# A change to a kernel

A Trainium2 kernel in raw Bass. Each change is traced through the code before it is run; then its result is given, and at the end why.

## The inputs

From the reference program:

~~~python
D_MODEL = 2048
BATCH = 1
SEQ = 256
DEPTH = 1
CHUNK = 64
HEAD_DIM = 64
A_Q_HEADS = D_MODEL // 2 // HEAD_DIM
A_KV_HEADS = A_Q_HEADS // 8
A_GROUP = A_Q_HEADS // A_KV_HEADS
A_WINDOW = 128
A_WINDOW_CHUNKS = A_WINDOW // CHUNK
B_HEADS = D_MODEL // 2 // HEAD_DIM
B_LEFT_CHUNKS = 8
B_REL_CLIP = 256
T5_BUCKETS = 32
T5_MAX_DIST = 128
D_FF = -(-8 * D_MODEL // (3 * 256)) * 256
A_QW = A_Q_HEADS * HEAD_DIM
A_KVW = A_KV_HEADS * HEAD_DIM
B_W = B_HEADS * HEAD_DIM
IN_COLS = A_QW + 2 * A_KVW + 3 * B_W + 2 * D_MODEL
EPS = 1e-6
NEG = -1e30
kernel_name = 'hybrid_swa_sink_chunk_relbias_block'
_drawn_inputs = setup_inputs
def setup_inputs(seed: int = 0) -> dict:
    key = jax.random.key(seed)
    ks = jax.random.split(key, 17)
    def nrm(k, shape, scale):
        return jax.random.normal(k, shape, jnp.float32) * scale
    return {
        'x': nrm(ks[0], (BATCH, SEQ, D_MODEL), 1.0),
        'norm_mix_g': 1.0 + nrm(ks[1], (DEPTH, D_MODEL), 0.02),
        'w_in': nrm(ks[2], (DEPTH, D_MODEL, IN_COLS), D_MODEL ** -0.5),
        'q_norm_a': 1.0 + nrm(ks[3], (DEPTH, HEAD_DIM), 0.02),
        'k_norm_a': 1.0 + nrm(ks[4], (DEPTH, HEAD_DIM), 0.02),
        'sink_a': nrm(ks[5], (DEPTH, A_Q_HEADS), 1.0),
        't5_bias': nrm(ks[6], (T5_BUCKETS, A_Q_HEADS), 0.3),
        'q_norm_b': 1.0 + nrm(ks[7], (DEPTH, HEAD_DIM), 0.02),
        'k_norm_b': 1.0 + nrm(ks[8], (DEPTH, HEAD_DIM), 0.02),
        'rel_bias_b': nrm(ks[9], (DEPTH, B_HEADS, 2 * B_REL_CLIP + 1), 0.3),
        'w_branch_a': nrm(ks[10], (DEPTH, A_QW, D_MODEL), A_QW ** -0.5),
        'w_branch_b': nrm(ks[11], (DEPTH, B_W, D_MODEL), B_W ** -0.5),
        'w_out': nrm(ks[12], (DEPTH, D_MODEL, D_MODEL), D_MODEL ** -0.5),
        'norm_ffn_g': 1.0 + nrm(ks[13], (DEPTH, D_MODEL), 0.02),
        'w_ffn_gate': nrm(ks[14], (DEPTH, D_MODEL, D_FF), D_MODEL ** -0.5),
        'w_ffn_up': nrm(ks[15], (DEPTH, D_MODEL, D_FF), D_MODEL ** -0.5),
        'w_ffn_down': nrm(ks[16], (DEPTH, D_FF, D_MODEL), D_FF ** -0.5),
    }
def setup_inputs(seed=0):
    import zlib
    import numpy as np
    out = dict(_drawn_inputs(seed))
    spreads = {}
    factors = {'norm_mix_g': 8.0,
     'q_norm_a': 8.0,
     'k_norm_a': 8.0,
     'sink_a': 8.0,
     'q_norm_b': 8.0,
     'k_norm_b': 8.0,
     'norm_ffn_g': 3.788}
    for name, (base, spread) in spreads.items():
        noise = np.random.default_rng([zlib.crc32(name.encode()), seed]).standard_normal(out[name].shape)
        drawn = base * np.exp(spread * noise) if base else spread * noise
        out[name] = __import__('jax').numpy.asarray(drawn.astype(out[name].dtype))
    for name, factor in factors.items():
        out[name] = (out[name] * factor).astype(out[name].dtype)
    return out
~~~

## The kernel

This version passes the check below. Parts that the changes do not touch are left out, as marked.

~~~python
from contextlib import ExitStack
import numpy as np
import concourse.bass as bass
from concourse import mybir
F32 = mybir.dt.float32
F32R = mybir.dt.float32r
ACT = mybir.ActivationFunctionType
ALU = mybir.AluOpType
AX = mybir.AxisListType
P = 128
COLS = 512
GROUP = COLS // P
HD = 64
PIECE_KT = 2
CHUNK_KT = 4
RAW_SLOTS = 4
SPLIT_SLOTS = 4
BIAS_SLOTS = 4
FF_BLOCKS = 4
UNIT_KT = 4
UNIT = UNIT_KT * COLS
HI_SLOTS = 4
LO_SLOTS = 3
QUAD_SLOTS = 6
EPS = 1e-6
NEG = -1e30
REL = 384
SPINS = (6, 6, 12, 4)
ORIGIN = 255
class Job:
    def __init__(self, kind, n, weight, row0, col0, cols, kts, lhs, kt0, pair):
        self.kind = kind
        self.n = n
        self.first = n == 0
        self.weight, self.row0, self.col0, self.cols = weight, row0, col0, cols
        self.kts, self.pieces = kts, kts // PIECE_KT
        self.lhs, self.kt0 = lhs, kt0
        self.pair = pair
        self.piece0 = 0
        self.off = 0
        self.set = None
        self.slot = 0
        self.done = 0
        self.prev = self.before = None
# ... lines 45 to 56 left out
        j.before = stepped(a.before, b.before, i, False)
# ... lines 58 to 63 left out
    def job(kind, n, weight, row0, col0, cols, kts, lhs, kt0, pair=None):
        if pair is None:
            pair = turn[0]
            turn[0] ^= 1
        jobs.append(Job(kind, n, weight, row0, col0, cols, kts, lhs, kt0, pair))
        return jobs[-1]
# ... lines 70 to 96 left out
        j.before = last_of.get(j.pair)
# ... lines 98 to 100 left out
            sets += 1
    at = 0
    for start, width, count in loops:
        segments.append(jobs[at:start])
        segments.append((jobs[start:start + width], jobs[start + width:start + 2 * width], count))
        at = start + width * count
    segments.append(jobs[at:])
    return jobs, segments
class Unit:
    def __init__(self, panel, name, raw, kt0):
        self.panel, self.name, self.raw, self.kt0 = panel, name, raw, kt0
        self.index = self.hi = self.lo = 0
class Panel:
    def __init__(self, n, kind, col, kts, prev):
        self.n, self.kind, self.col, self.kts, self.prev = n, kind, col, kts, prev
        self.block = self.block_slot = self.row = self.down = 0
        self.unit, self.order = {}, []
        self.slot, self.landed = {}, {}
    def add_unit(self, name, raw, kt0):
        self.unit[name] = Unit(self, name, raw, kt0)
    def add_products(self):
        for name, raw in (("M1", "11"), ("M5", "11"), ("M6", "11"), ("M2", "21"), ("M7", "12"), ("M3", "22"),
                          ("M4", "21")):
            self.add_unit(name, raw, 0)
        rest = self.kts // UNIT_KT - 2
        for half in range(2):
            for i in range(rest):
                name = f"N{2 * half + i}"
                self.add_unit(name, name, (2 + i) * UNIT_KT)
    def index(self, *names):
        return max(self.unit[name].index for name in names if name in self.unit)
    @property
    def a_done(self):
        return self.index("M2", "N0", "N1")
    @property
    def b_done(self):
        return self.index("M4", "N0", "N1")
    @property
    def c_done(self):
        return self.index("M3", "N2", "N3")
class Load:
    def __init__(self, panel, name, half, kt0):
        self.panel, self.name, self.half, self.kt0 = panel, name, half, kt0
        self.slot, self.freed = 0, None
FIRST_ORDER = ("O0", "M1", "O1", "M5", "O2", "M6", "O3", "M2", "M7", "N0", "M3", "N1", "M4")
ORDER = ("M1", "N2-", "M5", "N3-", "M6", "M2", "M7", "N0", "M3", "N1", "M4")
SHORT_ORDER = ("M1", "N2-", "M5", "N3-", "M6", "M2", "M7", "M3", "N0", "M4")
def plan_panels(kt, ff_cols, d_cols, first_index):
    last_out = Panel(-1, "out", d_cols - 1, kt, None)
    for i in range(kt // UNIT_KT):
        last_out.add_unit(f"O{i}", f"O{i}", i * UNIT_KT)
    panels = []
    def panel(kind, col, kts):
        panels.append(Panel(len(panels), kind, col, kts, panels[-1] if panels else None))
        panels[-1].add_products()
        return panels[-1]
    down = 0
    for block, ff in enumerate(range(0, ff_cols, FF_BLOCKS)):
        k = min(FF_BLOCKS, ff_cols - ff)
        for i in range(k):
            p = panel("gu", ff + i, kt)
            p.block, p.block_slot = block, i
        for m in range(d_cols // 2):
            p = panel("down", m, k * GROUP)
            p.block, p.row, p.down = block, ff * GROUP, down
            down += 1
    index = first_index
    for p in panels:
        short = p.kind == "down" and p.col == 0 and p.kts < kt
        for name in SHORT_ORDER if short else ORDER if p.n else FIRST_ORDER:
            owner = p.prev if name[-1] == "-" else last_out if name[0] == "O" else p
            if name[0:2] in owner.unit:
                p.order.append(owner.unit[name[0:2]])
        if p is panels[-1]:
            p.order += [p.unit[name] for name in ("N2", "N3") if name in p.unit]
        for u in p.order:
            u.index = index
            index += 1
    return last_out, panels
def plan_splits(units, first_out, pieces):
    hi = [first_out, pieces - 2, pieces, None]
    lo = [first_out, pieces - 2, pieces]
    for u in units:
        if u.panel.n == 1 and hi[-1] is None:
            hi[-1] = pieces
        u.hi = min((i for i in range(HI_SLOTS) if hi[i] is not None), key=lambda i: hi[i])
        u.lo = min(range(LO_SLOTS), key=lambda i: lo[i])
        u.hi_after, u.lo_after = hi[u.hi], lo[u.lo]
        hi[u.hi] = lo[u.lo] = u.index + 1
def plan_loads(units, first_free):
    loads, held, count = [], [None] * QUAD_SLOTS, [0] * QUAD_SLOTS
    needs = {"M1": ("11",), "M5": ("12",), "M6": ("22",), "M2": ("21",)}
    where = {"11": (0, 0), "12": (1, 0), "21": (0, UNIT_KT), "22": (1, UNIT_KT)}
    for u in units:
# ... lines 195 to 200 left out
    def last_use(load):
        p = load.panel
        return {"11": lambda: p.unit["M4"].index - 0.5, "12": lambda: p.unit["M7"].index,
                "22": lambda: p.index("M3", "M7"), "21": lambda: p.unit["M4"].index}.get(
                    load.name, lambda: p.unit[load.name].index)()
    for load in loads:
# ... lines 207 to 212 left out
        load.panel.slot[load.name] = slot
        load.panel.landed[load.name] = 16 * count[slot]
    return loads
def build(nc, x, norm_mix_g, w_in, q_norm_a, k_norm_a, sink_a, t5_bias, q_norm_b, k_norm_b, rel_bias_b,
          w_branch_a, w_branch_b, w_out, norm_ffn_g, w_ffn_gate, w_ffn_up, w_ffn_down, onehot, out):
    _, S, D = x.shape
    T = S // P
    KT = D // P
    NB = D // COLS
    QA, QB = w_branch_a.shape[1], w_branch_b.shape[1]
    KVA = (w_in.shape[2] - QA - 3 * QB - 2 * D) // 2
    HA = QA // HD
    KVH = KVA // HD
    PAIRS = QA // P
    NATT = 2 * PAIRS
    NH = COLS // HD
    NG = 2 * KT + 4
    HP = P // 2
    assert T == 2 and KVA == P and QA == QB and HA == t5_bias.shape[1] and S == 4 * HD
    jobs, segments = plan(D, QA, KVA, QB)
    PIECES = jobs[-1].piece0 + jobs[-1].pieces
    last_out, panels = plan_panels(KT, w_ffn_gate.shape[2] // COLS, NB, PIECES)
    units = [u for panel in panels for u in panel.order]
    loads = plan_loads(units, [PIECES - 2 * RAW_SLOTS + 2 * slot + 2 for slot in range(RAW_SLOTS)] + [0, 1])
    SETS = 2 + max(j.set for j in jobs if j.set is not None)
    FIRST_OUT = next(j.piece0 for j in jobs if j.kind == "out")
# ... lines 239 to 242 left out
    with ExitStack() as ctx:
        top = [nc.sbuf_base + (-nc.sbuf_base) % 64]
        def take(nbytes):
            offset = top[0]
            top[0] += nbytes + (-nbytes) % 32
            return offset
        def at(name, shape, dt, offset):
            return nc.alloc_sbuf_tensor_at(name, shape, dt, offset=offset)
        def sb(name, shape, dt=F32):
            return at(name, shape, dt, take(int(np.prod(shape[1:])) * 4))
        def sem(name):
            return ctx.enter_context(nc.semaphore(name))
# ... lines 255 to 319 left out
        x_rs = sb("x_rs", [P, T])
        h_ss = sb("h_ss", [P, T, NB])
        h_sum = sb("h_sum", [P, T])
        h_ms = sb("h_ms", [P, T])
        h_rs = sb("h_rs", [P, T])
# ... lines 325 to 335 left out
        table = nc.dram_tensor("bias_table_a", [HA, REL], F32, kind="Internal").ap()
        bank = [ctx.enter_context(nc.psum_tensor(f"bank{i}", [P, COLS], F32)) for i in range(8)]
        S_BANK, T_BANK = 4, 6
# ... lines 339 to 360 left out
        x_rs_ready = sem("x_rs_ready")
        h_ss_ready = sem("h_ss_ready")
        h_sum_ready = sem("h_sum_ready")
        h_rs_ready = sem("h_rs_ready")
        x_turned = sem("x_turned")
# ... lines 366 to 397 left out
        sum_ready = sem("sum_ready")
# ... lines 399 to 427 left out
        def evacuated(j):
            return {"qk": lambda: (heads_ready, j.set + 1), "kv": lambda: (heads_ready, j.set + 1),
                    "v": lambda: (v_ready, j.n + 1), "ga": lambda: (ga_ready, j.n + 1),
                    "gb": lambda: (gb_open, T * (j.n + 1)), "ba": lambda: (branch_a_gated, T * (j.n + 1)),
                    "bb": lambda: (branch_b_gated, T * (j.n + 1)), "out": lambda: (h_ready, j.n + 1)}[j.kind]()
        def staged_for(j):
            return {"qk": lambda: (heads_normed, j.set + 1), "kv": lambda: (heads_normed, j.set + 1),
                    "bb": lambda: (merged, j.n + 1), "out": lambda: (h_ready, j.n + 1)}[j.kind]()
        def set_read(j):
            return {"qk": lambda: (qk_ready, T * (j.set + 1)), "kv": lambda: (qk_ready, T * (j.set + 1)),
                    "bb": lambda: (mT_ready, T * (j.n + 1)), "out": lambda: (scaled_ready, j.n + 1)}[j.kind]()
        def columns(j):
            return bass.ds(j.n * COLS, COLS) if not isinstance(j.n, int) else slice(j.n * COLS, (j.n + 1) * COLS)
        def columns_of(n):
            return slice(n * COLS, (n + 1) * COLS)
        def downs_before(panel):
            return len([p for p in panels if p.kind == "down" and p.n < panel.n])
        def hidden_turned(panel):
            return T * panel.col - panel.block - (panel.block_slot > 0)
        def groups(n):
            return bass.ds(n * GROUP, GROUP) if not isinstance(n, int) else slice(n * GROUP, (n + 1) * GROUP)
        def tokens(t):
            return slice(t * P, (t + 1) * P)
        def by_group(tile):
            return tile.rearrange("p (k s) -> p k s", k=GROUP)
        def scores_of(tile, e, t):
            return tile[:, e, 0:2 * P] if t else tile[:, e, 2 * P:3 * P]
        def att_step(j, k, ahead):
            a = j.piece0 + k - ATT_PIECE0 - ahead
            return a if a >= 0 and isinstance(j.off, int) else -1
        def run(engine, do_job):
            for segment in segments:
                if isinstance(segment, list):
                    for j in segment:
                        do_job(j)
                else:
                    first, second, count = segment
                    with engine.Fori(0, count) as i:
                        for a, b in zip(first, second):
                            do_job(stepped(a, b, i))
        def sums(panel, name):
            return {"P": 3 * panel.n + 1, "R": 3 * panel.n + 2, "Z": 3 * panel.n + 3}[name]
        def a_bank(panel):
            return bank[0]
        def b_bank(panel):
            return bank[1]
        def c_bank(panel):
            return bank[2 + 2 * ((panel.n + 1) % 2)]
        def e_bank(panel):
            return bank[3 + 2 * ((panel.n + 1) % 2)]
        block = ctx.enter_context(nc.Block())
        @block.sync
        def _(sp):
            x_view = x[0].rearrange("(t p) d -> p t d", p=P)
            out_view = out[0].rearrange("(t p) d -> p t d", p=P)
            def load_chunk(j, q):
                c = j.piece0 // 2 + q
                slot = c % RAW_SLOTS
                if c >= RAW_SLOTS:
                    sp.wait_ge(lo_ready, 2 * (c - RAW_SLOTS) + 2 + j.off)
                w = weights[j.weight]
                rows = slice(j.row0 + q * CHUNK_KT * P, j.row0 + (q + 1) * CHUNK_KT * P)
                src = w[0, rows, bass.ds(j.col0, j.cols)].rearrange("(k p) n -> p k n", p=P)
                dst = raw[:, slot, 0:CHUNK_KT * j.cols].rearrange("p (k n) -> p k n", n=j.cols)
                sp.dma_start(dst, src).then_inc(landed[slot], 16)
            def load_first(j, k):
                width = PIECE_KT * P
                cs = slice(k * width, (k + 1) * width)
                sp.dma_start(x_rows[:, :, cs], x_view[:, :, cs]).then_inc(x_landed[k], 16)
                src = weights[j.weight][0, cs, bass.ds(j.col0, j.cols)].rearrange("(k p) n -> p k n", p=P)
                dst = raw[:, k // 2, k % 2 * PIECE_KT * COLS:(k % 2 + 1) * PIECE_KT * COLS]
                sp.dma_start(dst.rearrange("p (k n) -> p k n", n=COLS), src).then_inc(first_landed[k], 16)
# ... lines 500 to 557 left out
            last_gu = [panel for panel in panels if panel.kind == "gu"][-1]
            sp.wait_ge(piece_used, last_gu.index("M3", "M7") + 1)
            sp.wait_ge(out_added0, 16 * (last.down - last.col))
            sp.wait_ge(out_added1, 16 * (last.down - last.col))
# ... lines 562 to 571 left out
        def _(pool):
            steps = [0]
            def in_order(ins):
                steps[0] += 1
                ins.then_inc(pool_step, 1)
                pool.wait_ge(pool_step, steps[0])
# ... lines 578 to 588 left out
            def rsqrt(dst, mean, sums, n, width, ready):
                in_order(nc.gpsimd.tensor_scalar(mean, sums, 1.0 / n, EPS, ALU.mult, ALU.add))
                nc.gpsimd.tensor_tensor(dst, mean, minus_half[:, 0:width], ALU.pow).then_inc(ready, 1)
            pool.wait_ge(x_ss_ready, T)
# ... lines 593 to 602 left out
            def store_h(n):
                cs = columns_of(n)
                pool.wait_ge(h_ready, n + 1)
                pool.dma_start(out_view[:, :, cs], h[:, :, cs]).then_inc(h_stored, 16)
            for n in range(NB - 1):
                store_h(n)
            def sum_q(panel):
                pool.wait_ge(quad_landed[panel.slot["22"]], panel.landed["22"])
                pool.wait_ge(sum_ready, sums(panel, "P"))
                pool.dma_start(quad[panel.slot["12"]][:], quad[panel.slot["22"]][:],
                               accum_op=ALU.add).then_inc(q_summed, 16)
            def add_out(panel, half):
                evacuated, added = ((evacuated0, out_added0), (evacuated1, out_added1))[half]
                cs = slice((2 * panel.col + half) * COLS, (2 * panel.col + half + 1) * COLS)
                pool.wait_ge(evacuated, T * (panel.down + 1))
                pool.dma_start(out_view[:, :, cs], evac[:], accum_op=ALU.add).then_inc(added, 16)
            for panel in panels:
                sum_q(panel)
                if panel.n == 0:
                    store_h(NB - 1)
                    pool.wait_ge(h_sum_ready, 1)
                    rsqrt(h_rs[:], h_ms[:], h_sum[:], D, T, h_rs_ready)
                    pool.wait_ge(h_stored, 16 * NB)
                if panel.prev is not None and panel.prev.kind == "down":
                    add_out(panel.prev, 0)
                    add_out(panel.prev, 1)
        @block.scalar
        def _(act):
            A = nc.scalar.activation
            def split_hi(j, k):
                p = j.piece0 + k
                c = p // 2
                if j.prev is None:
                    act.wait_ge(first_landed[p], 16)
                else:
                    act.wait_ge(landed[c % RAW_SLOTS], 16 * (c // RAW_SLOTS) + 2 * j.off)
                if p >= SPLIT_SLOTS:
                    act.wait_ge(piece_used, p - SPLIT_SLOTS + 1 + j.off)
                w = PIECE_KT * j.cols
                A(w_hi[:, p % SPLIT_SLOTS, 0:w], raw[:, c % RAW_SLOTS, (p % 2) * w:(p % 2 + 1) * w],
                  ACT.Copy).then_inc(hi_ready, 1)
            def out_of_psum(j, dst, cols, func=ACT.Copy, scale=x_rs):
                for t in range(T):
                    ins = A(dst(t), bank[2 * j.pair + t][:, cols], func, scale=scale[:, t:t + 1])
                return ins
            def gained_to_hi(i):
                act.wait_ge(x_turned, i + 1)
                for c in range(2):
                    kt = 2 * i + c
                    ins = A(xT_hi[:, kt, :], bank[4 + i % 4][:, c * S:(c + 1) * S], ACT.Copy, scale=g_col[:, kt:kt + 1])
                ins.then_inc(x_hi_ready, 1)
            def scaled_to_hi(n):
                act.wait_ge(scaled_ready, n + 1)
                ts = 1 if n == 0 else T
                A(xT_hi[:, groups(n), :].rearrange("p k (t s) -> p t k s", t=T)[:, 0:ts],
                  staged[:].rearrange("p t (k s) -> p t k s", k=GROUP)[:, 0:ts], ACT.Copy).then_inc(scaled_hi, 1)
            def turned_to_hi(j, dst, at_group):
                act.wait_ge(turned, j.set + 1)
                for t in range(T):
                    A(dst[:, groups(at_group), tokens(t)], bank[T_BANK + t][:].rearrange("p (k s) -> p k s", k=GROUP),
                      ACT.Copy).then_inc(rows_hi, 1)
# ... lines 664 to 681 left out
            def follow(j, k):
# ... lines 683 to 702 left out
                if j.kind == "gb" and k == 3:
                    act.wait_ge(ga_ready, NB)
                    if not j.first:
                        act.wait_ge(merged, j.n)
# ... lines 707 to 712 left out
                if j.kind == "out" and k == 4:
                    act.wait_ge(h_ready, j.n + 1)
                    if j.n:
                        act.wait_ge(h_ss_ready, T * j.n)
                    for t in range(T):
                        A(side_b[:, t, :], h[:, t, columns(j)], ACT.Square,
                          accum_out=h_ss[:, t, j.n:j.n + 1]).then_inc(h_ss_ready, 1)
                if j.kind == "out" and k == 6:
                    scaled_to_hi(j.n)
# ... lines 722 to 726 left out
            def exp_scores(i):
                s = i % 2
                act.wait_ge(top_ready, i + 1)
                for e in range(2):
                    for t in range(T):
                        v = scores_of(prob[:, s], e, t)
                        q = 2 * e + t
                        A(v, v, ACT.Exp, bias=minus_top[:, s, q:q + 1],
                          accum_out=row_sum[:, s, q:q + 1]).then_inc(exp_ready, 1)
                A(sink_exp[:, s, :], sink_gap[:, s, :], ACT.Exp).then_inc(exp_ready, 1)
            def copy_probT(i):
                act.wait_ge(prob_turned, i + 1)
                A(probT[:, i % 2, 0, :], bank[T_BANK][:, 0:3 * P], ACT.Copy).then_inc(probT_ready0, 1)
            def split_o(i):
                act.wait_ge(o_summed, i + 1)
                A(oT_hi[:, (i % 2) * PAIRS + i // 2, :], bank[T_BANK][:, 0:S], ACT.Copy).then_inc(o_hi, 1)
# ... lines 743 to 765 left out
            def unit_hi(u):
                panel, slot = u.panel, u.panel.slot[u.raw]
                if u.name in ("M5", "M6", "M4"):
                    act.wait_ge(sum_ready, sums(panel, {"M5": "P", "M6": "R", "M4": "Z"}[u.name]))
                elif u.name == "M7":
                    act.wait_ge(q_summed, 16 * (panel.n + 1))
                else:
                    act.wait_ge(quad_landed[slot], panel.landed[u.raw])
                act.wait_ge(piece_used, u.hi_after)
                if u.hi == HI_SLOTS - 1:
                    act.wait_ge(xT_ready, KT // PIECE_KT + NB)
                A(u_hi[u.hi][:], quad[slot][:], ACT.Copy).then_inc(hi_ready, 1)
            def gate_opened(panel, t):
                if t == 0:
                    act.wait_ge(a_summed, panel.n + 1)
                    if panel.col == 0:
                        act.wait_ge(h_rs_ready, 1)
                    else:
                        act.wait_ge(turned, SETS + panel.col)
                    if panel.block and panel.block_slot == 0:
                        act.wait_ge(out_added1, 16 * downs_before(panel))
                else:
                    act.wait_ge(piece_used, panel.b_done + 1)
                A(side_a[:, t, :], (a_bank, b_bank)[t](panel)[:], ACT.Sigmoid, scale=h_rs[:, t:t + 1]).then_inc(gate_open, 1)
# ... lines 790 to 800 left out
                    act.wait_ge(piece_used, panel.b_done + 1)
                else:
                    act.wait_ge(a_summed, panel.n + 1)
                which = ((a_bank, b_bank), (c_bank, e_bank))[half][t]
                A(evac[:, t, :], which(panel)[:], ACT.Copy).then_inc((evacuated0, evacuated1)[half], 1)
            def copy_m5(panel):
                act.wait_ge(piece_used, panel.unit["M5"].index + 1)
                if panel.n:
                    act.wait_ge(e_seeded, panel.n)
                A(m5, by_group(e_bank(panel)[:]), ACT.Copy).then_inc(m5_copied, 1)
            def copy_m1(panel):
                act.wait_ge(piece_used, panel.unit["M1"].index + 1)
                before = panel.prev
                if before is None:
                    act.wait_ge(h_ready, NB - 1)
                elif before.kind == "gu":
                    act.wait_ge(gate_ready, T * (before.col + 1))
                else:
                    act.wait_ge(evacuated0, T * (before.down + 1))
                A(b_bank(panel)[:], a_bank(panel)[:], ACT.Copy).then_inc(m1_copied, 1)
            def hidden_hi(panel):
                act.wait_ge(turned, SETS + panel.col + 1)
                if panel.block_slot == 0:
                    if panel.block:
                        act.wait_ge(fs_ready, panel.block)
                    A(f21, by_group(bank[T_BANK + 1][:]), ACT.Copy).then_inc(f21_ready, 1)
                for t in range(1 if panel.block_slot == 0 else T):
                    A(fT_hi[:, groups(panel.block_slot), tokens(t)], by_group(bank[T_BANK + t][:]),
                      ACT.Copy).then_inc(rows_hi, 1)
            def forms_hi(panel):
                act.wait_ge(fs_summed, panel.block + 1)
                A(fs_hi[:], fs[:], ACT.Copy).then_inc(fs_hi_ready, 1)
            def squares_of(n):
                act.wait_ge(h_ready, n + 1)
                for t in range(T):
                    A(side_b[:, t, :], h[:, t, columns_of(n)], ACT.Square,
                      accum_out=h_ss[:, t, n:n + 1]).then_inc(h_ss_ready, 1)
            def first_unit(u):
                panel = panels[0]
                if u.name == "M6":
                    copy_m1(panel)
                if u.name == "M7":
                    copy_m5(panel)
                unit_hi(u)
                if u.name == "O1":
                    squares_of(NB - 2)
                if u.name == "O2":
                    scaled_to_hi(NB - 2)
                if u.name == "M7":
                    squares_of(NB - 1)
                if u.name == "M3":
                    scaled_to_hi(NB - 1)
            def next_unit(panel, u):
                before = panel.prev
                if u.name == "M6":
                    copy_m1(panel)
                if u.name == "M7":
                    copy_m5(panel)
                unit_hi(u)
                own = u.panel is panel
                if before.kind == "gu":
                    if u.name == "N2" and not own:
                        gate_opened(before, 0)
                    if u.name == "M5":
                        gate_opened(before, 1)
                    if u.name == "N1" or u.name == "M3" and "N1" not in panel.unit:
                        hidden_hi(before)
                    if u.name == "M4" and before.block_slot == 1:
                        forms_hi(before)
                else:
                    if u.name == "N2" and not own:
                        evacuate(before, 0, 0)
                    if u.name == "M5":
                        evacuate(before, 0, 1)
                    if u.name == "M4":
                        evacuate(before, 1, 0)
                        evacuate(before, 1, 1)
            for u in panels[0].order:
                first_unit(u)
            for panel in panels[1:]:
                for u in panel.order:
                    next_unit(panel, u)
        @block.vector
        def _(dve):
            V = nc.vector
            steps = [0]
            def in_order(ins):
                steps[0] += 1
                ins.then_inc(dve_step, 1)
                dve.wait_ge(dve_step, steps[0])
            def split_lo(j, k):
                p = j.piece0 + k
                dve.wait_ge(hi_ready, p + 1 + j.off)
                w = PIECE_KT * j.cols
                V.tensor_tensor(w_lo[:, p % SPLIT_SLOTS, 0:w],
                                raw[:, p // 2 % RAW_SLOTS, (p % 2) * w:(p % 2 + 1) * w],
                                w_hi[:, p % SPLIT_SLOTS, 0:w].bitcast(F32), ALU.subtract).then_inc(lo_ready, 1)
            def gained_to_lo(i):
                dve.wait_ge(x_hi_ready, i + 1)
                for c in range(2):
                    kt = 2 * i + c
                    ins = V.scalar_tensor_tensor(xT_lo[:, kt, :], bank[4 + i % 4][:, c * S:(c + 1) * S],
                                                 g_col[:, kt:kt + 1], xT_hi[:, kt, :].bitcast(F32),
                                                 ALU.mult, ALU.subtract)
                ins.then_inc(xT_ready, 1)
            def scale_h(n, sets):
                dve.wait_ge(turned, sets)
                if n:
                    dve.wait_ge(xT_ready, KT // PIECE_KT + n)
                g0 = KT + n * GROUP
                for t in range(T):
                    ins = V.tensor_tensor(by_group(staged[:, t, :]), by_group(bank[T_BANK + t][:]),
                                          g_col[:, g0:g0 + GROUP, None].to_broadcast([P, GROUP, P]), ALU.mult)
                ins.then_inc(scaled_ready, 1)
            def scaled_to_lo(n):
                dve.wait_ge(scaled_hi, n + 1)
                turn = "p k (t s) -> p t k s"
                ts = 1 if n == 0 else T
                V.tensor_tensor(xT_lo[:, groups(n), :].rearrange(turn, t=T)[:, 0:ts],
                                staged[:].rearrange("p t (k s) -> p t k s", k=GROUP)[:, 0:ts],
                                xT_hi[:, groups(n), :].bitcast(F32).rearrange(turn, t=T)[:, 0:ts],
                                ALU.subtract).then_inc(xT_ready, 1)
            def turned_to_lo(dst_hi, dst_lo, at_group, sets_before, ready):
                for t in range(T):
                    dve.wait_ge(rows_hi, T * sets_before + t + 1)
                    V.tensor_tensor(dst_lo[:, groups(at_group), tokens(t)],
                                    bank[T_BANK + t][:].rearrange("p (k s) -> p k s", k=GROUP),
                                    dst_hi[:, groups(at_group), tokens(t)].bitcast(F32),
                                    ALU.subtract).then_inc(ready, 1)
            def head_view(tile, nh):
                return tile[:, :, 0:nh * HD].rearrange("p t (h d) -> p t h d", d=HD)
            def add_to_h(j, ready):
                for t in range(T):
                    ins = V.tensor_tensor(h[:, t, columns(j)], bank[2 * j.pair + t][:], h[:, t, columns(j)], ALU.add)
                ins.then_inc(ready, 1)
            def follow(j, k):
                if k == 3 and j.kind in ("ba", "bb", "out"):
                    dve.wait_ge(piece_used, j.piece0 + j.pieces + j.off)
                if j.kind in ("qk", "kv"):
                    nh = NH if j.kind == "qk" else KVH
                    heads = head_view(side_a, nh)
                    if k == 3:
                        dve.wait_ge(heads_ready, j.set + 1)
                        in_order(V.tensor_tensor(head_view(side_b, nh), heads, heads, ALU.mult))
                        if j.set:
                            dve.wait_ge(q_rs_ready, j.set)
                        V.tensor_reduce(q_ss[:, 0:T * nh], head_view(side_b, nh), AX.X, ALU.add)\
                            .then_inc(q_ss_ready, 1)
                    if k == 4:
# ... lines 950 to 967 left out
                if j.kind == "bb" and k == 3:
# ... lines 969 to 973 left out
                    dve.wait_ge(turned, j.set)
                    V.tensor_tensor(staged[:], side_a[:], side_b[:], ALU.add).then_inc(merged, 1)
                if j.kind == "bb" and k == 5:
                    turned_to_lo(mT_hi, mT_lo, j.n, j.n, mT_ready)
                if j.kind == "out":
# ... lines 979 to 983 left out
                    if k == 6:
# ... lines 985 to 988 left out
                        if j.n == 1:
                            V.tensor_tensor(by_group(xs[:, 0, :]), x21, by_group(staged[:, 1, :]), ALU.subtract)
                            in_order(V.scalar_tensor_tensor(xs[:, 1, :], xs[:, 2, :], -1.0, staged[:, 1, :],
                                                            ALU.mult, ALU.subtract))
                            V.tensor_tensor(xs[:, 3, :], xs[:, 1, :], staged[:, 0, :], ALU.add).then_inc(xs_summed, 1)
                    if k == 7 and j.n == 1:
                        dve.wait_ge(xs_hi_ready, 1)
                        V.tensor_tensor(xs_lo[:], xs[:], xs_hi[:].bitcast(F32), ALU.subtract).then_inc(xs_ready, 1)
            def softmax_top(i):
# ... lines 998 to 1004 left out
                for e in range(2):
                    for t in range(T):
# ... lines 1007 to 1010 left out
                        ins = V.tensor_tensor_reduce(out=scores_of(prob[:, s], e, t), in0=scores, in1=tile, scale=1.0,
                                                     scalar=start, op0=ALU.add, op1=ALU.max,
                                                     accum_out=top_logit[:, s, q:q + 1])
                ins.then_inc(scores_read, 1)
# ... lines 1015 to 1022 left out
            def softmax_scale(i):
                s = i % 2
                dve.wait_ge(exp_ready, 5 * (i + 1))
                in_order(V.tensor_tensor(denom[:, s, :], row_sum[:, s, :], sink_exp[:, s, :], ALU.add))
                in_order(V.reciprocal(inv[:, s, :], denom[:, s, :]))
                for e in range(2):
                    for t in range(T):
                        v = scores_of(prob[:, s], e, t)
                        V.tensor_scalar(v, v, inv[:, s, 2 * e + t:2 * e + t + 1], None, ALU.mult)\
                            .then_inc(prob_ready, 1)
            def copy_probT(i):
                dve.wait_ge(prob_turned, i + 1)
                V.tensor_copy(probT[:, i % 2, 1, :], bank[T_BANK + 1][:, 0:3 * P]).then_inc(probT_ready1, 1)
            def split_o(i):
                dve.wait_ge(o_hi, i + 1)
                at_kt = (i % 2) * PAIRS + i // 2
                V.tensor_tensor(oT_lo[:, at_kt, :], bank[T_BANK][:, 0:S], oT_hi[:, at_kt, :].bitcast(F32),
                                ALU.subtract).then_inc(o_ready, 1)
# ... lines 1041 to 1077 left out
            def unit_lo(u):
                dve.wait_ge(hi_ready, u.index + 1)
                dve.wait_ge(piece_used, u.lo_after)
                V.tensor_tensor(u_lo[u.lo][:], quad[u.panel.slot[u.raw]][:], u_hi[u.hi][:].bitcast(F32),
                                ALU.subtract).then_inc(lo_ready, 1)
            def sum_p(panel):
                dve.wait_ge(quad_landed[panel.slot["12"]], panel.landed["12"])
                dst = quad[panel.slot["11"]][:]
                V.tensor_tensor(dst, dst, quad[panel.slot["12"]][:], ALU.add).then_inc(sum_ready, 1)
            def sum_r(panel):
                dve.wait_ge(quad_landed[panel.slot["22"]], panel.landed["22"])
                dst = quad[panel.slot["11"]][:]
                V.tensor_tensor(dst, dst, quad[panel.slot["22"]][:], ALU.add).then_inc(sum_ready, 1)
            def sum_z(panel):
                dst = quad[panel.slot["21"]][:]
                V.tensor_tensor(dst, dst, quad[panel.slot["11"]][:], ALU.add).then_inc(sum_ready, 1)
            def seed_c(panel):
                dve.wait_ge(piece_used, panel.unit["M6"].index + 1)
                two_back = panel.prev.prev if panel.prev is not None else None
                if panel.n == 1:
                    dve.wait_ge(h_ready, NB)
                if two_back is not None and two_back.kind == "down":
                    dve.wait_ge(evacuated1, T * (two_back.down + 1))
                dve.wait_ge(m5_copied, panel.n + 1)
                V.tensor_tensor(by_group(c_bank(panel)[:]), m5, by_group(b_bank(panel)[:]),
                                ALU.subtract).then_inc(c_seeded, 1)
            def seed_e(panel):
                dve.wait_ge(piece_used, panel.unit["M7"].index + 1)
                V.tensor_tensor(by_group(e_bank(panel)[:]), m5, by_group(b_bank(panel)[:]),
                                ALU.subtract).then_inc(e_seeded, 1)
            def gated(panel, t):
                dve.wait_ge(gate_open, T * panel.col + t + 1)
                V.scalar_tensor_tensor(side_a[:, t, :], (a_bank, b_bank)[t](panel)[:], h_rs[:, t:t + 1], side_a[:, t, :],
                                       ALU.mult, ALU.mult).then_inc(gate_ready, 1)
            def hidden(panel, t):
                if t:
                    dve.wait_ge(piece_used, panel.c_done + 1)
                else:
                    dve.wait_ge(c_summed, panel.n + 1)
                dve.wait_ge(gate_ready, T * panel.col + t + 1)
                V.scalar_tensor_tensor(side_a[:, t, :], (c_bank, e_bank)[t](panel)[:], h_rs[:, t:t + 1],
                                       side_a[:, t, :], ALU.mult, ALU.mult).then_inc(hidden_ready, 1)
            def hidden_lo(panel):
                top = [bank[T_BANK + t][:] for t in range(T)]
                first = panel.block_slot == 0
                dve.wait_ge(rows_hi, T * NB + hidden_turned(panel) + (1 if first else T))
                if first:
                    if panel.block == 0:
                        dve.wait_ge(h_stored, 16 * NB)
                    dve.wait_ge(f21_ready, panel.block + 1)
                    in_order(V.tensor_tensor(by_group(fs[:, 2, :]), by_group(top[0]), f21, ALU.subtract))
                if panel.block_slot == 1:
                    V.tensor_tensor(by_group(fs[:, 0, :]), f21, by_group(top[1]), ALU.subtract)
                    in_order(V.scalar_tensor_tensor(fs[:, 1, :], fs[:, 2, :], -1.0, top[1], ALU.mult, ALU.subtract))
                    V.tensor_tensor(fs[:, 3, :], fs[:, 1, :], top[0], ALU.add).then_inc(fs_summed, 1)
                for t in range(1 if first else T):
                    V.tensor_tensor(fT_lo[:, groups(panel.block_slot), tokens(t)], by_group(top[t]),
                                    fT_hi[:, groups(panel.block_slot), tokens(t)].bitcast(F32),
                                    ALU.subtract).then_inc(fT_ready, 1)
            def forms_lo(panel):
                dve.wait_ge(fs_hi_ready, panel.block + 1)
                V.tensor_tensor(fs_lo[:], fs[:], fs_hi[:].bitcast(F32), ALU.subtract).then_inc(fs_ready, 1)
            def add_last_to_h():
                dve.wait_ge(piece_used, last_out.unit[f"O{KT // UNIT_KT - 1}"].index + 1)
                for t in range(T):
                    cs = columns_of(NB - 1)
                    ins = V.tensor_tensor(h[:, t, cs], bank[2 + t][:], h[:, t, cs], ALU.add)
                ins.then_inc(h_ready, 1)
            def first_unit(u):
                panel = panels[0]
                unit_lo(u)
                if u.name == "M1":
                    sum_p(panel)
                if u.name == "O1":
                    dve.wait_ge(piece_used, PIECES)
                    add_to_h(jobs[-1], h_ready)
                if u.name == "M5":
                    sum_r(panel)
                    scale_h(NB - 2, SETS - 1)
                if u.name == "O2":
                    scaled_to_lo(NB - 2)
                if u.name == "M7":
                    seed_c(panel)
                    add_last_to_h()
                if u.name == "N0":
                    scale_h(NB - 1, SETS)
                    dve.wait_ge(h_ss_ready, T * NB)
                    V.tensor_reduce(h_sum[:], h_ss[:], AX.X, ALU.add).then_inc(h_sum_ready, 1)
                if u.name == "M3":
                    seed_e(panel)
                    scaled_to_lo(NB - 1)
                if u.name == "N1":
                    sum_z(panel)
            def next_unit(panel, u):
                before = panel.prev
                gu = before.kind == "gu"
                own = u.panel is panel
                unit_lo(u)
                if u.name == "M1":
                    sum_p(panel)
                    if gu:
                        gated(before, 0)
                if u.name == "M5" and gu:
                    gated(before, 1)
                if u.name == "N3" and not own or u.name == "M5" and "N3" not in before.unit:
                    sum_r(panel)
                if u.name == "M2":
                    sum_z(panel)
                    if gu:
                        hidden(before, 0)
                if u.name == "M7":
                    if gu:
                        hidden(before, 1)
                    seed_c(panel)
                if u.name == "M3":
                    seed_e(panel)
                if gu and (u.name == "N1" or u.name == "M3" and "N1" not in panel.unit):
                    hidden_lo(before)
                if u.name == "M4" and gu and before.block_slot == 1:
                    forms_lo(before)
            for u in panels[0].order:
                first_unit(u)
            for panel in panels[1:]:
                for u in panel.order:
                    next_unit(panel, u)
            def add_part(half, t):
                which = ((a_bank, b_bank), (c_bank, e_bank))[half][t]
                dst = part[:, t, half * COLS:(half + 1) * COLS]
                V.tensor_tensor(dst, which(panels[-1])[:], dst, ALU.add).then_inc(tail_ready, 1)
            dve.wait_ge(part_landed, 16)
            dve.wait_ge(piece_used, max(panels[-1].a_done, panels[-1].b_done) + 1)
            add_part(0, 0)
            add_part(0, 1)
            dve.wait_ge(c_summed, panels[-1].n + 1)
            add_part(1, 0)
            dve.wait_ge(piece_used, panels[-1].c_done + 1)
            add_part(1, 1)
        @block.tensor
        def _(pe):
            M = nc.tensor.matmul
            turn = nc.tensor.transpose
            def turn_x(i):
                pe.wait_ge(x_landed[i], 16)
                if i >= 4:
                    pe.wait_ge(xT_ready, i - 3)
                for c in range(2):
                    for t in range(T):
                        col = (2 * i + c) * P
                        ins = turn(bank[4 + i % 4][:, c * S + t * P:c * S + (t + 1) * P], x_rows[:, t, col:col + P],
                                   ident[:])
                ins.then_inc(x_turned, 1)
            def spin(n):
                for _ in range(n):
                    turn(bank[7][:, 0:P], ident[:], ident[:])
            def turn_set(j):
                pe.wait_ge(*staged_for(j))
                src = h[:, :, columns(j)] if j.kind == "out" else staged
                for t in range(T):
                    for g in range(KVH if j.kind == "kv" else GROUP):
                        ins = turn(bank[T_BANK + t][:, g * P:(g + 1) * P], src[:, t, g * P:(g + 1) * P], ident[:])
                ins.then_inc(turned, 1)
# ... lines 1239 to 1252 left out
            def turn_probs(i):
                pe.wait_ge(prob_ready, 4 * (i + 1))
                if i:
                    pe.wait_ge(o_ready, i)
                for e in range(2):
                    for c in range(3):
                        cs = slice(c * P, (c + 1) * P)
                        ins = turn(bank[T_BANK + e][:, cs], prob[:, i % 2, e, cs], ident[:])
                ins.then_inc(prob_turned, 1)
# ... lines 1262 to 1276 left out
            def operand_ready(j, kt):
                g = kt // GROUP
                if j.kind == "ba" and j.first and g == 0:
                    pe.wait_ge(o_ready, NATT)
                if j.kind == "out" and j.first:
                    pe.wait_ge(mT_ready, T * (g + 1))
# ... lines 1283 to 1335 left out
            def product(u, dst, a_hi, a_lo, start):
                hi, lo = u_hi[u.hi], u_lo[u.lo]
                for k in range(UNIT_KT):
                    w = slice(k * COLS, (k + 1) * COLS)
                    M(dst[:], a_hi(k), hi[:, w], start=start and k == 0, stop=False, skip_group_check=True)
                    M(dst[:], a_lo(k), hi[:, w], start=False, stop=False, skip_group_check=True)
                    ins = M(dst[:], a_hi(k), lo[:, w], start=False, stop=k == UNIT_KT - 1, skip_group_check=True)
                return ins
            def rows_of(tiles, kt0, t):
                hi, lo = tiles
                return (lambda k: hi[:, kt0 + k, tokens(t)]), (lambda k: lo[:, kt0 + k, tokens(t)])
            def own(panel, kt0, t):
                return rows_of(flhs[panel.kind][0:2], kt0, t)
            def combined(panel, f):
                hi, lo = flhs[panel.kind][2:4]
                return (lambda k: hi[:, f, k * P:(k + 1) * P]), (lambda k: lo[:, f, k * P:(k + 1) * P])
            def left_ready(panel, group):
                if panel.kind == "gu":
                    pe.wait_ge(xT_ready, KT // PIECE_KT + group + 1)
                else:
                    pe.wait_ge(fT_ready, T * (panel.row // GROUP + group + 1) - panel.block - 1)
            def turn_hidden(panel):
                pe.wait_ge(hidden_ready, T * (panel.col + 1))
                if panel.col:
                    pe.wait_ge(fT_ready, hidden_turned(panel))
                    pe.wait_ge(f21_ready, panel.block + (panel.block_slot > 0))
                else:
                    pe.wait_ge(scaled_ready, NB)
                for t in range(T):
                    for g in range(GROUP):
                        ins = turn(bank[T_BANK + t][:, g * P:(g + 1) * P], side_a[:, t, g * P:(g + 1) * P], ident[:])
                ins.then_inc(turned, 1)
            def turn_h(n):
                pe.wait_ge(h_ready, n + 1)
                pe.wait_ge(scaled_ready, n)
                for t in range(T):
                    for g in range(GROUP):
                        c0 = n * COLS + g * P
                        ins = turn(bank[T_BANK + t][:, g * P:(g + 1) * P], h[:, t, c0:c0 + P], ident[:])
                ins.then_inc(turned, 1)
            def out_unit(u):
                pe.wait_ge(lo_ready, u.index + 1)
                if u.kt0 == 0:
                    pe.wait_ge(h_ready, NB - 2)
                for t in range(T):
                    ins = product(u, bank[2 + t], *rows_of((mT_hi, mT_lo), u.kt0, t), u.kt0 == 0)
                ins.then_inc(piece_used, 1)
            def unit(u):
                panel = u.panel
                before = panel.prev
                pe.wait_ge(lo_ready, u.index + 1)
                if u.name == "M1":
                    if before is None:
                        pe.wait_ge(h_ready, NB - 1)
                    elif before.kind == "gu":
                        pe.wait_ge(gate_ready, T * before.col + 1)
# ... lines 1392 to 1394 left out
                    ins = product(u, a_bank(panel), *own(panel, 0, 0), True)
                if u.name == "M5":
                    two_back = before.prev if before is not None else None
                    if panel.n == 1:
                        pe.wait_ge(h_ready, NB)
                    if two_back is not None and two_back.kind == "gu":
                        pe.wait_ge(hidden_ready, T * (two_back.col + 1))
# ... lines 1402 to 1407 left out
                    ins = product(u, e_bank(panel), *combined(panel, 0), True)
                if u.name == "M6":
                    pe.wait_ge(m1_copied, panel.n + 1)
                    ins = product(u, b_bank(panel), *combined(panel, 1), False)
                if u.name == "M2":
                    left_ready(panel, 1)
                    ins = product(u, a_bank(panel), *own(panel, UNIT_KT, 0), False)
                if u.name == "M7":
                    pe.wait_ge(c_seeded, panel.n + 1)
                    ins = product(u, b_bank(panel), *combined(panel, 2), False)
                if u.name == "M3":
                    pe.wait_ge(c_seeded, panel.n + 1)
                    ins = product(u, c_bank(panel), *combined(panel, 3), False)
                if u.name == "M4":
                    pe.wait_ge(e_seeded, panel.n + 1)
                    ins = product(u, b_bank(panel), *own(panel, UNIT_KT, 1), False)
                if u.name in ("N0", "N1", "N2", "N3"):
                    left_ready(panel, u.kt0 // GROUP)
                    top, bottom = (a_bank, b_bank) if u.name in ("N0", "N1") else (c_bank, e_bank)
                    ins = product(u, top(panel), *own(panel, u.kt0, 0), False)
                    if u.index == panel.a_done:
# ... lines 1429 to 1434 left out
            for u in panels[0].order:
                if u.name[0] == "O":
                    out_unit(u)
                else:
                    unit(u)
                if u.name == "M1":
                    turn_h(NB - 2)
                if u.name == "M2":
                    turn_h(NB - 1)
            for panel in panels[1:]:
                for u in panel.order:
                    unit(u)
                    if u.name == "M2" and panel.prev.kind == "gu":
                        turn_hidden(panel.prev)
_INS = ["x", "norm_mix_g", "w_in", "q_norm_a", "k_norm_a", "sink_a", "t5_bias", "q_norm_b", "k_norm_b", "rel_bias_b",
        "w_branch_a", "w_branch_b", "w_out", "norm_ffn_g", "w_ffn_gate", "w_ffn_up", "w_ffn_down"]
def t5_one_hot(buckets=32, max_dist=128):
    rel = np.arange(REL) - ORIGIN
    nb = buckets // 2
    exact = nb // 2
    n = np.abs(rel)
    large = exact + (np.log(np.maximum(n, 1) / exact) / np.log(max_dist / exact) * (nb - exact)).astype(np.int32)
    bucket = (rel > 0) * nb + np.where(n < exact, n, np.minimum(large, nb - 1))
    return (np.arange(buckets)[:, None] == bucket[None, :]).astype(np.float32)
def kernel(**inputs):
# ... lines 1460 to 1463 left out
    for name in _INS + ["onehot"]:
        a = t5_one_hot() if name == "onehot" else np.ascontiguousarray(inputs[name])
        arrays[f"in_{name}"] = a
        args.append(nc.dram_tensor(f"in_{name}", a.shape, mybir.dt.from_np(a.dtype), kind="ExternalInput").ap())
    out = nc.dram_tensor("out", inputs["x"].shape, F32, kind="ExternalOutput").ap()
# ... lines 1469 to 1472 left out
~~~

## The check

Each version is built for the chip and then run in the instruction-level simulator with its race detector on. The run must end, and the outputs must be finite and agree with the reference within bounds. A version can fail by a data race, a semaphore race, a deadlock, NaN or inf, wrong values, a read of memory that it has not written, or a refusal by the build. The simulator fills memory that was never written with NaN and refuses most reads of bytes that still belong to an earlier tile. The race detector takes semaphore waits and drains, with what follows from them, as order. Queue order serves between TensorE's matmuls and transposes, except in the row-tile case below; on another engine it does not order a compute instruction's write after an earlier compute instruction's read, whatever the distance. It also counts as data races, when nothing orders them, two engines on one PSUM bank and 32-partition quadrant, reads included; two matmuls from different row tiles of one tiling mode into one bank and quadrant; and two Pool instructions in which different Q7 cores both read or both write the same 16 partitions, the cores being counted from each operand's start partition. A wait on an engine's compute instruction covers its earlier compute instructions. Most reads of SBUF or PSUM bytes last written under another tensor's name are refused, padding included.

## Change 1, to the kernel above

~~~diff
--- before.py
+++ after.py
@@ -142,7 +142,7 @@
     def __init__(self, panel, name, half, kt0):
         self.panel, self.name, self.half, self.kt0 = panel, name, half, kt0
         self.slot, self.freed = 0, None
-FIRST_ORDER = ("O0", "M1", "O1", "M5", "O2", "M6", "O3", "M2", "M7", "N0", "M3", "N1", "M4")
+FIRST_ORDER = ("O0", "O1", "M1", "O2", "M5", "O3", "M6", "M2", "M7", "N0", "M3", "N1", "M4")
 ORDER = ("M1", "N2-", "M5", "N3-", "M6", "M2", "M7", "N0", "M3", "N1", "M4")
 SHORT_ORDER = ("M1", "N2-", "M5", "N3-", "M6", "M2", "M7", "M3", "N0", "M4")
 def plan_panels(kt, ff_cols, d_cols, first_index):
@@ -842,11 +842,11 @@
                 if u.name == "M7":
                     copy_m5(panel)
                 unit_hi(u)
-                if u.name == "O1":
+                if u.name == "M1":
                     squares_of(NB - 2)
-                if u.name == "O2":
+                if u.name == "M6":
                     scaled_to_hi(NB - 2)
-                if u.name == "M7":
+                if u.name == "N0":
                     squares_of(NB - 1)
                 if u.name == "M3":
                     scaled_to_hi(NB - 1)
@@ -1146,28 +1146,30 @@
             def first_unit(u):
                 panel = panels[0]
                 unit_lo(u)
-                if u.name == "M1":
-                    sum_p(panel)
                 if u.name == "O1":
                     dve.wait_ge(piece_used, PIECES)
                     add_to_h(jobs[-1], h_ready)
+                if u.name == "M1":
+                    sum_p(panel)
                 if u.name == "M5":
                     sum_r(panel)
+                if u.name == "O3":
                     scale_h(NB - 2, SETS - 1)
-                if u.name == "O2":
+                if u.name == "M6":
                     scaled_to_lo(NB - 2)
+                if u.name == "M2":
+                    add_last_to_h()
                 if u.name == "M7":
                     seed_c(panel)
-                    add_last_to_h()
                 if u.name == "N0":
                     scale_h(NB - 1, SETS)
-                    dve.wait_ge(h_ss_ready, T * NB)
-                    V.tensor_reduce(h_sum[:], h_ss[:], AX.X, ALU.add).then_inc(h_sum_ready, 1)
                 if u.name == "M3":
                     seed_e(panel)
                     scaled_to_lo(NB - 1)
-                if u.name == "N1":
                     sum_z(panel)
+                if u.name == "M4":
+                    dve.wait_ge(h_ss_ready, T * NB)
+                    V.tensor_reduce(h_sum[:], h_ss[:], AX.X, ALU.add).then_inc(h_sum_ready, 1)
             def next_unit(panel, u):
                 before = panel.prev
                 gu = before.kind == "gu"
~~~

### Trace

1. Hunks, in order.
 - `FIRST_ORDER` becomes O0 O1 M1 O2 M5 O3 M6 M2 M7 N0 M3 N1 M4. This touches unit indices, hi/lo slots, quad slots and the values of `hi_ready`, `lo_ready`, `piece_used` and `quad_landed`.
 - Scalar: `squares_of(2)` moves from O1 to M1, `scaled_to_hi(2)` from O2 to M6, and `squares_of(3)` from M7 to N0. This touches side_b, h_ss, xT_hi and staged.
 - Vector: `add_to_h` is still at O1, now ahead of `sum_p` in the queue. `scale_h(2)` moves from M5 to O3, `scaled_to_lo(2)` from O2 to M6, `add_last_to_h` from M7 to M2, `sum_z` from N1 to M3, and the h_ss reduction from N0 to M4. This touches banks 0-3, 6 and 7, h, staged, quad 21 and h_sum.

2. Numbers. KT = 16, NB = 4, T = 2. Let Q = PIECES. The indices are O0 Q, O1 Q+1, M1 Q+2, O2 Q+3, M5 Q+4, O3 Q+5, M6 Q+6, M2 Q+7, M7 Q+8, N0 Q+9, M3 Q+10, N1 Q+11, M4 Q+12. Each name still appears once, so panel 1 still starts at Q+13.

3. Split slots. `plan_splits` looks at position, not name.
 - O0 takes hi slot 0 (after FIRST_OUT), O1 slot 1 (after Q-2), M1 slot 2 (after Q).
 - O2 takes slot 0 after Q+1, and M5 takes slot 1 after Q+2.
 - M4 waits for Q+10, that is, for N0 to be used. The lo slots run the same way.
 Every unit from O2 on waits for the unit three back. Hi slot 3 opens only in panel 1, with its `xT_ready` wait of 12. The slot reuse is closed by `act.wait_ge(piece_used, u.hi_after)` and its Vector twin.

4. Does the start deadlock?
 - TensorE O0 needs `h_ready` 2, which out jobs 0 and 1 give.
 - Vector at O1 does `unit_lo`, waits `piece_used` Q, and adds out job 2, so `h_ready` becomes 3. The pieces precede O0 on TensorE and need nothing from this point.
 - TensorE M1 waits `h_ready` 3, then `turn_h(2)` needs `h_ready` 3 and `scaled_ready` 2.
 - Scalar's `squares_of(2)` at M1 needs the same 3, issued by Vector before it needs Scalar's M1 result.
 No cycle here.

5. Middle of panel 0.
 - Scalar M5 waits `sum_ready` 1, which Vector gives at M1.
 - Vector at O3 runs `scale_h(2)`, waiting `turned` SETS-1. TensorE issues that turn right after M1 (Q+2), and `xT_ready` 10 is from the earlier out jobs. `scaled_ready` is then 3.
 - Scalar at M6 runs `copy_m1` (M1 used, `h_ready` 3), takes `sum_ready` 2 from Vector's M5, and then `scaled_to_hi(2)` with `scaled_ready` 3.
 - Vector at M6 runs `scaled_to_lo(2)`, making `xT_ready` 11.
 TensorE N0 calls `left_ready(panel, 2)`, which needs 11. It sits three units later, so the later placement still precedes its consumer.

6. Last output column. Could `turn_h(3)` after M2 wait for ever? It needs `h_ready` 4. Vector at M2 first does `unit_lo(M2)`, so TensorE can run M2, then waits `piece_used` Q+6, where O3 is already ahead of M2 on TensorE. The add reads banks 2 and 3. Panel 0 otherwise uses `a_bank` 0, `b_bank` 1, `c_bank` 4 and `e_bank` 5. Panel 1 writes 2 and 3 only after `h_ready` NB, in M5 and in `seed_c`. There is neither a bank clash nor a cycle.

7. Banks 0 and 1. M1 writes bank 0 only after `pe.wait_ge(h_ready, NB - 1)`. `copy_m1` reads bank 0 and writes bank 1. TensorE between M1 and M6 runs `turn_h(2)` (6, 7), O2 (2, 3), M5 (5) and O3 (2, 3). M2, the next writer of bank 0, follows M6's wait on `m1_copied`. `seed_c` reads bank 1 after M6, and M7 waits `c_seeded`. `seed_e` reads it after M7, and M4 waits `e_seeded`. N0 and N1 go to banks 0 and 1, by name the `top, bottom` pair. The printed part of `unit` stops before the bottom product, and its lines are not changed.

8. Staged and xT. `scale_h(3)` at N0 overwrites staged. Its readers are `scaled_to_hi(2)` and `scaled_to_lo(2)`, and `dve.wait_ge(xT_ready, KT // PIECE_KT + n)` with 11 covers both, the Vector subtraction having waited `scaled_hi` 3. `turn_h(3)` overwrites banks 6 and 7 after `scaled_ready` 3. Then at M3 Scalar waits `scaled_ready` 4 and Vector `scaled_hi` 4, giving `xT_ready` 12 before TensorE N1 needs it. Vector M3 has no wait on N1.

9. `sum_z` one unit earlier: is the old content of quad 21 still being read? M2's Scalar read is covered by the `hi_ready` wait in `unit_lo(M2)`. M2's Vector read precedes a write on the same engine, which queue order does not cover. `seed_e` just before waits `piece_used` Q+9. M7 on TensorE waited `lo_ready` Q+9, beyond M2's increment. So that read is ordered. Quad 11 holds sum R, already awaited by Scalar before M6, and Scalar's M6 `hi_ready` has been awaited. The order P, R, Z of `sum_ready` stays 1, 2, 3, and M4 waits 3. Neither M7 (raw 12) nor M3 (raw 22) reads quad 21.

10. Does M4 on Scalar stall on Z? Z needs Vector to finish `scaled_to_lo(3)`, which needs Scalar's M3 actions. Those come before N1 and M4 on Scalar. Closed.

11. Squares. `squares_of(3)` at Scalar N0 waits `h_ready` 4 (Vector M2, earlier than anything needing Scalar N0). side_b is written twice by Scalar, at M1 and N0. Between them Scalar waits `piece_used` Q+6 and above, which implies later `hi_ready` increments were seen, hence the first squares finished. Does `m5` share side_b? Its definition is left out, but the earlier code also wrote side_b after `copy_m5` and before `seed_e`, so the overlap of lifetimes is not new.

12. The reduction at M4 waits `h_ss_ready` 8, which comes from N0. Pool's `rsqrt` follows, then `h_rs_ready`. Its first printed user is `gate_opened(panel 0, 0)` in panel 1. Pool must pass this to reach `sum_q` of panel 1, needed at M7 of panel 1. Vector's panel 0 M4 does not depend on that. `h_stored` 64 needs `h_ready` 4 and, since `sum_q` of panel 0 precedes the last store on Pool, also load 22 and `sum_ready` 1, which Vector gives at M1. No cycle.

13. Quad loads. The apparent order is O0 O1 11 O2 12 O3, then 22 and 21. `sum_p` at Q+2 needs 12, within the first six. `sum_r` at Q+4 needs 22, which can reuse O0's slot, last read at index Q. 21 can use O1's. `plan_loads` and `load_quad` are partly left out, but no need precedes a release. `last_use` of 11 is M4's index minus 0.5, and `sum_z` now finishes further ahead of it. SP's reuse waits are computed from the same plan.

14. Same-engine pairs `unit_lo(M1)`/`sum_p` and `unit_lo(M5)`/`sum_r` keep their adjacency and waits. The edit changes neither the instructions nor the semaphores between them. The moved Vector adds into h touch columns of groups 2 and 3, whose readers all wait on `h_ready`.

15. Weighing. No moved action comes later than its first consumer, and each earlier one has its producer ahead of it. The riskiest new access is `sum_z` writing quad 21 at M3, closed by `dve.wait_ge(piece_used, panel.unit["M7"].index + 1)` in `seed_e`. What remains uncertain is the unprinted load planner, where the slot assignment of the first quads shifts. The forecast is that the version passes.

Verdict before the run: it passes the check (chance of passing: 85 in 100).

### Result

The version passed the check.

## Why change 1 passed

A near version failed with a data race:

~~~text
RaceCondition: Single-core race (core 0)
READ(quad0_54) without proper synchronization with prior op WRITE(quad0_54) which is DVE instruction #580, but this READ is only synchronized with DVE instructions through #578.
Prior Instruction I-3506 : DVE TensorTensor wait:S[quad_landed2]>=16 out=[dt.float32@quad0_54_set:[[2048, 128], [1, 2048]]] in=[dt.float32@quad0_54_set:[[2048, 128], [1, 2048]], dt.float32@quad2_56_set:[[2048, 128], [1, 2048]]] op=AluOpType.add  update:S[sum_ready]++1
[cut]
~~~

From that version to this one:

~~~diff
--- before.py
+++ after.py
@@ -1152,7 +1152,7 @@
                 if u.name == "M1":
                     sum_p(panel)
-                if u.name == "O2":
+                if u.name == "M5":
                     sum_r(panel)
-                if u.name == "M5":
+                if u.name == "O3":
                     scale_h(NB - 2, SETS - 1)
                 if u.name == "M6":
~~~

The tightest spot is quad "11" in panel 0. `sum_p` turns it into P at M1, M5 must read P, and then `sum_r` overwrites it. The new `FIRST_ORDER` puts O2 between M1 and M5. The near version ran `sum_r` at O2; this one keeps it under `if u.name == "M5":`, after `unit_lo(u)`.

That call's `dve.wait_ge(hi_ready, u.index + 1)` waits for Scalar's M5 split, which itself waited `sum_ready` 1. It therefore orders `sum_p` before `sum_r`, and Scalar's read of P before the overwrite.

The message gives the earlier write as a DVE add into `quad0_54` that increments `sum_ready`, but it does not name the reader. Two pairs fit #578 and #580:
- `sum_p` as #580, read by `sum_r`. O2's split gives order only through the second `add_to_h` addition, by `h_ready` 3 in `squares_of`. This is the likelier pair, since `quad2_56` at its first landing fits load "12".
- `sum_r` as #580, read by Scalar's M5 split, which waits only for `sum_p`.

The slot choice lies in left-out lines. The M5 placement closes both pairs. By the code, `sum_r` at O2 would also replace P in the Vector M5 split (values not run). The deciding rule for the likelier pair, that on an engine other than TensorE a wait or an explicit drain, and not queue order, puts one compute instruction's read after an earlier one's write, is the checker's.

On a chip. No chip run of this version is shown, and a pass in the simulator leaves that open.

The trace in hindsight. The forecast was right. Steps 4 to 10 settle the waits, banks and `sum_z`. The critical pair is barely treated: step 14 says the M1 and M5 pairs "keep their adjacency and waits", which leans on the passing code and never shows that `sum_p` is ordered before `sum_r`, or that Scalar has read P, through M5's `hi_ready` wait. Step 11 on `m5` rests on a left-out definition and on the earlier code, and step 13 on the left-out parts of `plan_loads` and `load_quad`. The pass settles both doubts for the checker.

To carry over. When units are reordered around in-place sums in one buffer, check for each sum that the unit reading the previous value has been split by both engines, and that a wait covers the previous sum's write, before the next sum is issued.
